# A change to a kernel

A Trainium2 kernel in Tile. Each change is traced through the code before it is run; then its result is given, and at the end why.

## The inputs

From the reference program:

~~~python
D_MODEL = 1024
BATCH = 1
SEQ = 1024
DEPTH = 2
DEC_BATCH = 1
DEC_SEQ = 512
PAST_LEN = 128
N_EVEN = (DEPTH + 1) // 2
N_ODD = DEPTH // 2
BLOCK = 128
ROPE_THETA = 10000.0
EPS = 1e-6
HEAD_DIM = 64
CONV_CH = D_MODEL // 2
CONV_WIDTH = 31
SWA_HEADS = (D_MODEL // 2) // HEAD_DIM
SWA_KV_HEADS = 2
WINDOW = 128
DIFF_HEADS = (D_MODEL // 2) // (2 * HEAD_DIM)
DIFF_WIDTH = DIFF_HEADS * 2 * HEAD_DIM
SSM_INNER = D_MODEL // 2
SSM_HEAD_DIM = 64
SSM_HEADS = SSM_INNER // SSM_HEAD_DIM
SSM_GROUPS = 2
SSM_STATE = 128
SSM_CONV = 5
SSM_CHUNK = 128
SSM_CONV_DIM = SSM_INNER + 2 * SSM_GROUPS * SSM_STATE
EVEN_SPLITS = (2 * CONV_CH, CONV_CH, SWA_HEADS * HEAD_DIM, SWA_KV_HEADS * HEAD_DIM,
               SWA_KV_HEADS * HEAD_DIM, SWA_HEADS * HEAD_DIM)
ODD_SPLITS = (DIFF_WIDTH, DIFF_WIDTH, DIFF_WIDTH, DIFF_WIDTH,
              SSM_INNER, SSM_CONV_DIM, SSM_HEADS, SSM_HEADS)
IN_EVEN = sum(EVEN_SPLITS)
IN_ODD = sum(ODD_SPLITS)
F32 = jnp.float32
~~~

The reference program's inputs, by name, type and shape:

~~~text
x_prompt: float32 [1, 1024, 1024]
x_sample: float32 [1, 512, 1024]
norm_g: float32 [2, 1024]
w_in0: float32 [1, 1024, 2816]
conv_w: float32 [1, 31, 512]
conv_b: float32 [1, 512]
conv_ln_g: float32 [1, 512]
conv_ln_b: float32 [1, 512]
sink: float32 [1, 8]
w_out0: float32 [1, 1024, 1024]
w_in1: float32 [1, 1024, 3600]
lambda_q1: float32 [1, 64]
lambda_k1: float32 [1, 64]
lambda_q2: float32 [1, 64]
lambda_k2: float32 [1, 64]
diff_norm_g: float32 [1, 128]
ssm_conv_w: float32 [1, 5, 1024]
ssm_conv_b: float32 [1, 1024]
dt_bias_f: float32 [1, 8]
dt_bias_b: float32 [1, 8]
a_log_f: float32 [1, 8]
a_log_b: float32 [1, 8]
d_skip: float32 [1, 8]
ssm_norm_g: float32 [1, 512]
w_out1: float32 [1, 1024, 1024]
final_norm_g: float32 [1024]
~~~

## The kernel

This version passes the check below. Parts that the changes do not touch are left out, as marked.

~~~python
import math
from contextlib import ExitStack, nullcontext
import numpy as np
import concourse.bass as bass
import concourse.tile as tile
from concourse import mybir
from concourse._compat import with_exitstack
F32 = mybir.dt.float32
F32R = mybir.dt.float32r
AF = mybir.ActivationFunctionType
ALU = mybir.AluOpType
AX = mybir.AxisListType
PSUM = bass.MemoryType.PSUM
DRAM = bass.MemoryType.DRAM
P = 128
DM = 1024
KT = DM // P
CH = 512
EPS = 1e-6
BIG = -1e30
LAM_INIT = 0.8 - 0.6 * math.exp(-0.3 * 1)
PC_G0, PC_G1, PC_GF, PC_CB, PC_LG, PC_LB = 0, 8, 16, 24, 28, 32
PC_CW = 36
PC_SB = PC_CW + 124
PC_SW = PC_SB + 8
PC_DG = PC_SW + 40
PC_SG = PC_DG + 1
PC_DTB = PC_SG + 4
PC_AL = PC_DTB + 1
NPRM = PC_AL + 1
RW_SINK, RW_DS, RW_LAM = 0, 8, 16
NROW = 16 + 256
PHASES = {
    "A1": (dict(cs=2, a=2, xs=1, fir=3, y6=5), dict(pjx=4, msx=1)),
    "A2": (dict(raw=2, v2=1, k4=3, v4=1, ct=4, ss=1, m2=1, sq=1, pT=5, pr=10, q6=2), dict(pjx=1, s1=3, trx=1)),
    "B1a": (dict(ct=10, ss=1, sq=1, dt=3, m2=3, a=3, y6=2), dict(pjx=4, msx=1)),
    "B1z": (dict(zr=2, zw=8, vw=8), dict(pjx=5)),
    "B1b": (dict(rk=2, lk=4, cs=2, p4=4, x3=2, bc=2, xd=2, y=2, t=1, nx=4, pb=1, yc=2, zt=1), dict(sg=1, msx=2, trx=1)),
    "B2": (dict(k4=4, v2=2, v4=2, q6=2, raw=2, pr=4, m2=2, sq=1, pT=3, ss=1, ct=2), dict(s1=2, trx=1)),
    "O1": (dict(sq=4, ct=16, ss=1, fin=16), dict(pjx=5)),
}
SHARED = dict(wr=3, e2=4, bcs=1)
BANKS = dict(pj=1, tr=1, ms=1)
@with_exitstack
def trunk_kernel(ctx, tc, x_p, x_s, xt_p, xt_s, w0, w1, wz, wdt, wo0, wo1, prm_d, row_d, cos_d, sin_d, cst_d, dlt_d, y_p, y_s):
    nc = tc.nc
    V, S, G, T_ = nc.vector, nc.scalar, nc.gpsimd, nc.tensor
    dma = nc.sync.dma_start
    def pool(name, bufs, **kw):
        return ctx.enter_context(tc.tile_pool(name=name, bufs=bufs, **kw))
    cp = pool("cp", 1)
    wp = pool("wp", 3)
    tp = pool("tp", 2)
    xp = pool("xp", 6)
    dp = pool("dp", 1, space=DRAM)
    pp = pool("pp", 1, space=PSUM)
    cnt = [0]
    def nm(s):
        cnt[0] += 1
        return f"{s}_{cnt[0]}"
    ph = {}
    def phase(name):
        if "stack" in ph:
            ph["stack"].close()
        st = ExitStack()
        if name is not None:
            ph["sb"], ph["ps"] = PHASES[name]
            kw = {} if not ph.get("on") else {"reuse_waits": "tile"}
            ph["on"] = True
            ph["sbp"] = {t: st.enter_context(tc.tile_pool(name=f"s{name}_{t}", bufs=1, **kw)) for t in ph["sb"]}
            ph["psp"] = {t: st.enter_context(tc.tile_pool(name=f"p{name}_{t}", bufs=1, space=PSUM, **kw))
                         for t in ph["ps"]}
        ph["stack"] = st
    def sb(tag, shape, dt=F32):
        if tag in SHARED:
            return wp.tile(list(shape), dt, tag=tag, name=nm(tag), bufs=SHARED[tag])
        return ph["sbp"][tag].tile(list(shape), dt, tag=tag, name=nm(tag), bufs=ph["sb"][tag])
    def pm(tag, shape=(P, CH)):
        extra = ph["ps"].get(tag + "x", 0)
        if extra:
            n = ph[tag] = (ph.get(tag, -1) + 1) % (BANKS[tag] + extra)
            if n >= BANKS[tag]:
                tag += "x"
        if tag in BANKS:
            return pp.tile(list(shape), F32, tag=tag, name=nm(tag), bufs=BANKS[tag])
        return ph["psp"][tag].tile(list(shape), F32, tag=tag, name=nm(tag), bufs=ph["ps"][tag])
    def x16():
        return xp.tile([P, KT, CH], F32R, tag="x16", name=nm("x16"))
    def tiny(n, tag, bufs=3):
        return tp.tile([P, n], F32, tag=tag, name=nm(tag), bufs=bufs)
    def const(shape, name, src=None, dt=F32):
        t = cp.tile(list(shape), dt, tag=name, name=name)
        if src is not None:
            dma(out=t, in_=src)
        return t
    def dram(shape, name, dt=F32):
        return dp.tile(list(shape), dt, tag=name, name=name)
    PAIR = (P, 2, CH)
    QUAD = (P, 4, P)
    HEADS = (P, 8, 64)
# ... lines 101 to 108 left out
    mhalf = const([P, 12], "mhalf")
    V.memset(mhalf, -0.5)
    SQ = [(x_p, y_p, 0, 2), (x_s, y_s, 2, 1)]
    XT = [xt_p, xt_s]
    CHUNKS = [(0, 0), (0, 1), (1, 0)]
    def xin(g):
        s, c = CHUNKS[g]
        return SQ[s][0].rearrange("(k p) t -> p k t", p=P)[:, :, c * CH:(c + 1) * CH]
    def yout(g):
        s, c = CHUNKS[g]
        return SQ[s][1].rearrange("(k p) t -> p k t", p=P)[:, :, c * CH:(c + 1) * CH]
    def pos(g):
        c = CHUNKS[g][1]
        return slice(c * CH, (c + 1) * CH)
    def tok(g):
        return slice(g * CH, (g + 1) * CH)
    TT = 3 * CH
    NBT = TT // P
    R = NBT * 8
    x1d = dram([P, KT, TT], "x1d")
    x2d = dram([P, KT, TT], "x2d")
    catd = [dram([P, KT, TT], f"cat{i}d") for i in range(2)]
    qd = [dram([4, P, TT], f"q{i}d") for i in range(2)]
    kd = [dram([1 if i == 0 else 4, P, TT], f"k{i}d") for i in range(2)]
    vd = [dram([1 if i == 0 else 4, P, NBT, P], f"v{i}d") for i in range(2)]
    gd = [dram([P, 4, TT], f"g{i}d") for i in range(3)]
    xbd = dram([P, NBT, 768], "xbd")
    bcd = dram([P, 4, TT], "bcd")
    pvd = dram([P, NBT, CH], "pvd")
    zd = dram([P, NBT, CH], "zd")
    acd = dram([2, 3, R, P], "acd")
    nld = dram([2, NBT * 2, 12, P], "nld")
    def rstd_of(ssq, n, scale, eps=None):
        v = tiny(12, "v")
        if eps is None:
            V.tensor_scalar(out=v[:, 0:n], in0=ssq, scalar1=scale, scalar2=EPS, op0=ALU.mult, op1=ALU.add)
        else:
            V.scalar_tensor_tensor(out=v[:, 0:n], in0=ssq, scalar=scale, in1=eps, op0=ALU.mult, op1=ALU.add)
        r = tiny(12, "r")
        G.tensor_tensor(out=r[:, 0:n], in0=v[:, 0:n], in1=mhalf[:, 0:n], op=ALU.pow)
        return r
    def tok_sum(slabs, n=4, tag="ms"):
        acc = pm(tag, (P, 12))[:, 0:n]
        for t in range(n):
            for i, sl in enumerate(slabs):
                T_.matmul(acc[:, t:t + 1], sl[:, t * P:(t + 1) * P], ones[:, 0:1],
                          start=(i == 0), stop=(i == len(slabs) - 1))
        return acc
    def tok_bcast(r, n=4, copy=True):
        bc = pm("ms", (P, n * P))
        for t in range(n):
            ph["last"] = T_.matmul(bc[:, t * P:(t + 1) * P], r[:, t:t + 1].to_broadcast([P, P]), ident,
                                   start=True, stop=True)
        if not copy:
            return bc
        o = sb("bcs", (P, n * P))
        S.activation(out=o, in_=bc, func=AF.Copy)
        return o
    def split_into(x, xh, xl, eng, g=None):
        if g is None:
            S.activation(out=xh, in_=x, func=AF.Copy)
            eng.tensor_tensor(out=xl, in0=x, in1=xh.bitcast(F32), op=ALU.subtract)
        else:
            S.activation(out=xh, in_=x, func=AF.Copy, scale=g)
            V.scalar_tensor_tensor(out=xl, in0=x, scalar=g, in1=xh.bitcast(F32), op0=ALU.mult, op1=ALU.subtract)
    def scaled(x, gcol, k, bc, n=2):
        for i in range(n):
            V.scalar_tensor_tensor(out=x[:, i, :], in0=x[:, i, :], scalar=prm[:, gcol + k + i:gcol + k + i + 1],
                                   in1=bc, op0=ALU.mult, op1=ALU.mult)
    def wide(tag="y6"):
        return sb(tag, (P, 3, CH)) if tag == "y6" else sb("a", (P, 3, CH + 30))[:, :, 0:CH]
    def tok_load(g):
        sq, c = CHUNKS[g]
        if g:
            slot = xp.tile([P, 4, DM], F32, tag="x16", name=nm("x16"))
        xt = []
        for t in range(4):
            if g:
                xt.append(slot[:, t, :])
            else:
                xt.append(sb("cs", (P, DM)) if t < 2 else
                          sb("a", (P, 3, CH + 30)).rearrange("p g t -> p (g t)")[:, 0:DM])
            dma(out=xt[t], in_=XT[sq][c * CH + t * P:c * CH + (t + 1) * P, :])
        return xt
    def tok_ssq(xt):
        ssq = tiny(12, "ssq")[:, 0:4]
        for t in range(4):
            S.activation(out=xt[t], in_=xt[t], func=AF.Square, accum_out=ssq[:, t:t + 1])
        return ssq
    def x_load(g, ks):
        x, n = [], 3
        for k in range(ks.start, ks.stop, n):
            m = min(n, ks.stop - k)
            t = wide("a" if g == 1 and k == 6 else "y6")[:, 0:m, :]
            dma(out=t, in_=xin(g)[:, k:k + m, :])
            x += [(t, k, m)]
        return x
    def norm_first(x, ssq, copy=True):
        bc = tok_bcast(rstd_of(ssq, 4, 1.0 / DM), 4, copy)
        gate_ins.append(ph["last"])
        xh, xl = x16(), x16()
        for t, k, n in x:
            for i in range(n):
                scaled(t[:, i:i + 1, :], PC_G0, k + i, bc, 1)
                split_into(t[:, i, :], xh[:, k + i, :], xl[:, k + i, :], G if (k + i) // 3 == 1 else V)
        return xh, xl
    gate_ins = []
    HK = KT // 2
    def load_w(src, n=P, order=(0, 1), early=False):
        r = {}
        for i in order:
            if early:
                raw = sb("xs", (P, HK, P))
                wh, wl = (sb("fir", (P, HK, P), F32R) for _ in range(2))
            else:
                raw = sb("wr", (P, HK, P))[:, :, 0:n]
                wh, wl = (wp.tile([P, HK, P], F32R, tag=tg, name=nm(tg))[:, :, 0:n] for tg in ("wh", "wl"))
            dma(out=raw, in_=src[:, HK * i:HK * i + HK, :])
            S.activation(out=wh, in_=raw, func=AF.Copy)
            G.tensor_tensor(out=wl, in0=raw, in1=wh.bitcast(F32), op=ALU.subtract)
            r[i] = (wh, wl)
        return r
    def proj(w, x, m=P, ks=tuple(range(KT)), after=None, k0=0):
        xh, xl = x
        acc = pm("pj")[0:m, 0:xh.shape[2]]
        if after is None:
            after, held = ph.get("hold"), ks[0:1]
        else:
            held = [k for k in ks if k >= k0]
        for k in ks:
            wh, wl = w[k // HK]
            kk = k % HK
            with nullcontext() if after is None or k not in held else tc.issue_after(after.ins):
                T_.matmul(acc, wh[:, kk, :], xh[:, k, :], start=(k == ks[0]), stop=False)
                T_.matmul(acc, wh[:, kk, :], xl[:, k, :], start=False, stop=False)
                T_.matmul(acc, wl[:, kk, :], xh[:, k, :], start=False, stop=(k == ks[-1]))
        return acc
    phase("A1")
    s = [tok_ssq(tok_load(0))]
    dma(out=prm, in_=prm_d)
    x = [x_load(0, range(0, 3))]
    dma(out=cst, in_=cst_d[:, 0:5, :])
    wg = load_w(w0[1], order=(0,))
    x[0] += x_load(0, range(3, 8))
    wg.update(load_w(w0[1], order=(1,)))
    wv = load_w(w0[0], order=(0,))
    wv.update(load_w(w0[0], order=(1,), early=True))
    xt = [tok_load(1)]
    x += [x_load(1, range(8))]
    xt += [tok_load(2)]
    s += [tok_ssq(xt[0])]
    xn = [norm_first(x[0], s[0], False), norm_first(x[1], s[1])]
    s += [tok_ssq(xt[1])]
    xn += [norm_first(x_load(2, range(8)), s[2])]
    w_first = wg, wv
    rows = const([P, 16], "rows", row_d[0, 0:16].partition_broadcast(P))
    cs_ = {}
    def load_cs():
        for n, src in (("cos", cos_d), ("sin", sin_d)):
            cs_[n] = sb("cs", (P, 1024))
            dma(out=cs_[n], in_=src)
    cr = const([P, 4, P], "cr", dt=F32R)
    ngt = sb("fir", (P, 3, P))
    dma(out=ngt, in_=cst_d[:, 5:8, :])
    V.tensor_copy(out=cr[:, 0, :], in_=ident)
    V.tensor_copy(out=cr[:, 1:4, :], in_=ngt)
    ident_r, neg_lo, neg_hi = cr[:, 0, :], cr[:, 1, :], cr[:, 3, :]
    cwh = const([P, 4, 32], "cwh")
    V.memset(cwh, 0.0)
    V.tensor_scalar(out=cwh[:, :, 0:31], in0=prm[:, PC_CW:PC_CW + 124].rearrange("p (j t) -> p j t", j=4), scalar1=0.5,
                    scalar2=None, op0=ALU.mult)
    cws = const([P, 4, 16], "cws")
    V.tensor_tensor(out=cws, in0=cwh[:, :, 0::2], in1=cwh[:, :, 1::2], op=ALU.add)
    cb2 = const([P, 4], "cb2")
    V.tensor_scalar(out=cb2, in0=prm[:, PC_CB:PC_CB + 4], scalar1=2.0, scalar2=None, op0=ALU.mult)
    dgs = const([P, 1], "dgs")
    V.tensor_scalar(out=dgs, in0=prm[:, PC_DG:PC_DG + 1], scalar1=1.0 - LAM_INIT, scalar2=None, op0=ALU.mult)
    dgh = const([P, 1], "dgh")
    V.tensor_scalar(out=dgh, in0=dgs, scalar1=0.5, scalar2=None, op0=ALU.mult)
    nsink = const([P, 8], "nsink")
    V.tensor_scalar(out=nsink, in0=rows[:, RW_SINK:RW_SINK + 8], scalar1=-1.0, scalar2=None, op0=ALU.mult)
    acoef = const([40, 1], "acoef")
    S.activation(out=acoef, in_=prm[0:40, PC_AL:PC_AL + 1], func=AF.Exp)
    V.tensor_scalar(out=acoef, in0=acoef, scalar1=-1.0, scalar2=None, op0=ALU.mult)
    lt0 = sb("fir", (P, 2, 2, 64))
    dma(out=lt0.rearrange("p a b d -> p (a b d)"), in_=row_d[0, RW_LAM:RW_LAM + 256].partition_broadcast(P))
    lpr = sb("fir", (P, 2, 64))
    V.tensor_tensor(out=lpr, in0=lt0[:, :, 0, :], in1=lt0[:, :, 1, :], op=ALU.mult)
    ls = const([P, 2], "ls")
    V.tensor_reduce(out=ls, in_=lpr, axis=AX.X, op=ALU.add)
    S.activation(out=ls, in_=ls, func=AF.Exp)
    nlam = const([P, 1], "nlam")
    V.tensor_tensor(out=nlam, in0=ls[:, 1:2], in1=ls[:, 0:1], op=ALU.subtract)
    V.tensor_scalar(out=nlam, in0=nlam, scalar1=-LAM_INIT, scalar2=None, op0=ALU.add)
    rk, lk, cyc = [], [], {"n": -1}
    def load_rk():
        t = sb("p4", (P, 768))[0:35]
        dma(out=t, in_=dlt_d)
        for i in range(4):
            if i < 2:
                r = sb("rk", (35, 8, P), F32R)
                for h in range(2):
                    V.tensor_copy(out=r[:, 4 * h:4 * h + 4, :], in_=t[:, 0:512].rearrange("p (a b) -> p a b", a=4))
                rk.append(r)
            l = sb("lk", (35, 2, P), F32R)
            V.tensor_copy(out=l, in_=t[:, 512:768].rearrange("p (a b) -> p a b", a=2))
            lk.append(l)
    def gate(acc, dst):
        t = sb("e2", (P, CH))
        S.activation(out=t, in_=acc, func=AF.Silu)
        dma(out=dst, in_=t)
    def gate2(acc, dst):
        t = sb("e2", (P, CH))
        S.activation(out=t, in_=acc, func=AF.Tanh, scale=0.5)
        V.scalar_tensor_tensor(out=t, in0=t, scalar=1.0, in1=acc, op0=ALU.add, op1=ALU.mult)
        dma(out=dst, in_=t)
    def rope(acc, scale, g, dst):
        cs = pos(g)
        r, rs = sb("e2", (P, CH)), sb("e2", (P, CH))
        S.activation(out=r, in_=acc, func=AF.Copy, scale=scale)
        for b in range(4):
            o = b ^ 1
            dma(out=rs[32 * b:32 * b + 32, :], in_=r[32 * o:32 * o + 32, :])
        V.tensor_tensor(out=r, in0=r, in1=cs_["cos"][:, cs], op=ALU.mult)
        G.tensor_tensor(out=rs, in0=rs, in1=cs_["sin"][:, cs], op=ALU.mult)
        V.tensor_tensor(out=r, in0=r, in1=rs, op=ALU.add)
        dma(out=dst[:, tok(g)], in_=r)
    def to_tok(src, n=4):
        pt = pm("tr", (P, n, P))
        for t in range(n):
            T_.transpose(pt[:, t, :], src[:, t * P:(t + 1) * P], ident)
        return pt
    def vproj(acc, g, dst):
        vt = sb("e2", (P, CH))
        S.activation(out=vt, in_=acc, func=AF.Copy)
        pt = to_tok(vt)
        vo = sb("e2", QUAD)
        S.activation(out=vo, in_=pt, func=AF.Copy)
        dma(out=dst[:, 4 * g:4 * g + 4, :], in_=vo)
    def each(w, fn):
        for g in range(3):
            fn(proj(w, xn[g]), g)
    def padded(pad):
        a = sb("a", (P, 3, CH + 2 * pad))
        for g, o in ((0, 0), (1, pad + CH), (2, 0), (2, pad + CH)):
            V.memset(a[:, g, o:o + pad], 0.0)
        return a
    def halo(a, pad):
        V.tensor_copy(out=a[:, 0, pad + CH:2 * pad + CH], in_=a[:, 1, pad:2 * pad])
        V.tensor_copy(out=a[:, 1, 0:pad], in_=a[:, 0, CH:CH + pad])
    GO = (2, 0, 1)
    cv, cvs = [], {}
    def glu_units(j):
        st_ = {}
        def one(g):
            if g == 0:
                st_["w"] = (load_w(w0[2 * j + 1]), load_w(w0[2 * j])) if j else w_first
                st_["a"] = padded(15)
            wg, wv = st_["w"]
            th = sb("e2", (P, CH))
            S.activation(out=th, in_=proj(wg, xn[g]), func=AF.Tanh, scale=0.5)
            V.scalar_tensor_tensor(out=st_["a"][:, g, 15:15 + CH], in0=th, scalar=1.0, in1=proj(wv, xn[g], after=gate_ins[g + 1] if j == 0 and g < 2 else None, k0=(2, 4, 0)[g]),
                                   op0=ALU.add, op1=ALU.mult)
        return st_, [lambda g=g: one(g) for g in range(3)]
    def conv_units(j, st_):
# ... lines 374 to 386 left out
        def taps(s0, s1):
            a, xs, f = st_["a"], st_["xs"], st_["f"]
            for t in range(s0, s1):
                V.scalar_tensor_tensor(out=f[0], in0=a[:, :, 2 * t + 1:2 * t + 512:2], scalar=cwh[:, j, 2 * t:2 * t + 1],
                                       in1=f[0], op0=ALU.mult, op1=ALU.add)
                if t < 15:
                    V.scalar_tensor_tensor(out=f[1], in0=a[:, :, 2 * t:2 * t + 513:2],
                                           scalar=cwh[:, j, 2 * t + 1:2 * t + 2], in1=f[1], op0=ALU.mult, op1=ALU.add)
                V.scalar_tensor_tensor(out=f[2], in0=xs[:, :, t:t + 256], scalar=cws[:, j, t:t + 1],
                                       in1=f[2], op0=ALU.mult, op1=ALU.add)
        def end():
            f = st_["f"]
            y = sb("y6", (P, 3, CH))
            V.tensor_tensor(out=y[:, :, 1::2], in0=f[0], in1=f[1][:, :, 1:257], op=ALU.add)
            V.tensor_tensor(out=f[0], in0=f[0], in1=f[1][:, :, 0:256], op=ALU.add)
            V.tensor_tensor(out=y[:, :, 0::2], in0=f[2], in1=f[0], op=ALU.subtract)
            cv.append(y)
            if j == 1:
                cvs["s"] = wide()
            if j:
                V.tensor_tensor(out=cvs["s"], in0=cv[0] if j == 1 else cvs["s"], in1=y, op=ALU.add)
        return [begin] + [lambda i=i: taps(i, i + 3) for i in range(1, 16, 3)] + [end]
    def conv_ln():
        sm = cvs["s"]
        for g in GO:
            mu = pm("ms")
            T_.matmul(mu, mean_w, sm[:, g, :], start=True, stop=True)
            for j in range(4):
                y = cv[j][:, g, :]
                V.tensor_tensor(out=y, in0=y, in1=mu, op=ALU.subtract)
                sq = sm[:, g, :] if j == 0 else sb("fir", (P, CH))
                S.activation(out=sq, in_=y, func=AF.Square)
                if j:
                    V.tensor_tensor(out=sm[:, g, :], in0=sm[:, g, :], in1=sq, op=ALU.add)
            bc = tok_bcast(rstd_of(tok_sum([sm[:, g, :]], 4, "tr"), 4, 1.0 / 512), 4, False)
            for j in range(4):
                y = cv[j][:, g, :]
# ... lines 424 to 428 left out
    def load_k(src, t0, T):
        kk = []
        for t in range(2):
            lr = slice(64 - 64 * t, 128 - 64 * t)
            raw = sb("raw", (P, T))
            for a in range(2):
                dma(out=raw[64 * a:64 * a + 64], in_=src[64 * t:64 * t + 64, t0:t0 + T])
            kt = sb("k4", (P, T), F32R)
            S.activation(out=kt, in_=raw, func=AF.Copy)
            G.tensor_tensor(out=kt[lr], in0=raw[lr], in1=kt[lr].bitcast(F32), op=ALU.subtract)
            kk.append(kt)
        return kk
    def load_q(n, srcs):
        raw = sb("raw", (P, 2, n))
        for t in range(2):
            for a in range(2):
                srcs(raw[64 * a:64 * a + 64, t], t)
        q = sb("q6", (P, 3, n), F32R)
        S.activation(out=q[:, 0:2], in_=raw, func=AF.Copy)
        for t in range(2):
            hr = slice(64 * t, 64 * t + 64)
            G.tensor_tensor(out=q[hr, 2], in0=raw[hr, t], in1=q[hr, t].bitcast(F32), op=ALU.subtract)
        return q
    def swa_units(s):
        _, _, g0, ncs = SQ[s]
        t0, T = g0 * CH, ncs * CH
        NB = T // P
        st_ = {}
        def start():
            st_["k"] = load_k(kd[0][0], t0, T)
            raw = sb("raw", (P, NB, 2, 64))
            dma(out=raw.rearrange("p b g d -> p b (g d)"), in_=vd[0][0, :, t0 // P:t0 // P + NB, :])
            vt = sb(f"v{NB // 2}", (P, NB, 2, P), F32R)
            S.activation(out=vt[:, :, :, 0:64], in_=raw, func=AF.Copy)
            G.tensor_tensor(out=vt[:, :, :, 64:128], in0=raw, in1=vt[:, :, :, 0:64].bitcast(F32), op=ALU.subtract)
            st_["v"] = vt
            fetch_q(0)
        def fetch_q(b):
            tq = slice(t0 + b * P, t0 + (b + 1) * P)
            q = load_q(CH, lambda d, t: dma(out=d.rearrange("p (j t) -> p j t", j=4),
                                            in_=qd[0][:, 64 * t:64 * t + 64, tq].rearrange("j p t -> p j t")))
            st_["q", b] = q.rearrange("p g (j t) -> p g j t", j=4)
        def scores(b, g):
            kk = st_["k"]
            k0, k1 = max(b - 1, 0), min(b + 2, NB)
            nk = k1 - k0
            if g == 1 and b + 1 < NB:
                fetch_q(b + 1)
            q = st_["q", b]
            nmx, den = tiny(4, "nmx"), tiny(4, "den")
            hr, hs = slice(64 * g, 64 * g + 64), slice(4 * g, 4 * g + 4)
            prs = st_[b, g] = []
            for j in range(4):
                o = pm("s1")[:, 0:nk * P]
                ph["seen"] = T_.matmul(o, q[:, g, j, :], kk[g][:, k0 * P:k1 * P], start=True, stop=False)
                T_.matmul(o, q[hr, 2, j, :], kk[g][hr, k0 * P:k1 * P], start=False, stop=False)
                T_.matmul(o.rearrange("p (b c) -> p b c", c=P), ident_r, cr[:, (1 if k0 < b else 2):(4 if k1 > b + 1 else 3), :],
                          start=False, stop=True)
                mx = nmx[:, j:j + 1]
                V.tensor_reduce(out=mx, in_=o, axis=AX.X, op=ALU.max, negate=True)
                V.tensor_tensor(out=mx, in0=mx, in1=nsink[:, 4 * g + j:4 * g + j + 1], op=ALU.min)
                pr = sb("pr", (P, 384))[:, 0:nk * P]
                S.activation(out=pr, in_=o, func=AF.Exp, bias=mx, accum_out=den[:, j:j + 1])
                prs.append(pr)
            es = tiny(4, "es")
            V.tensor_tensor(out=es, in0=nmx, in1=rows[:, RW_SINK + 4 * g:RW_SINK + 4 * g + 4], op=ALU.add)
            S.activation(out=es, in_=es, func=AF.Exp)
# ... lines 496 to 500 left out
        def values(b, g):
            vtok, prs = st_["v"], st_[b, g]
            k0, k1 = max(b - 1, 0), min(b + 2, NB)
            nk = k1 - k0
            hr = slice(64 * g, 64 * g + 64)
# ... lines 506 to 509 left out
            for kb in range(nk):
# ... lines 511 to 514 left out
                split_into(pt, ph_, pl_, V)
                T_.matmul(oacc, vtok[:, k0 + kb, g, :], ph_, start=(kb == 0), stop=False)
                T_.matmul(oacc, vtok[:, k0 + kb, g, :], pl_, start=False, stop=(kb == nk - 1))
            S.activation(out=ot[hr], in_=oacc[hr], func=AF.Copy)
            V.tensor_tensor(out=ot[hr], in0=ot[hr], in1=oacc[64 - 64 * g:128 - 64 * g], op=ALU.add)
            if g:
                dma(out=catd[0][:, 4:8, t0 + b * P:t0 + (b + 1) * P], in_=ot)
        def unit(i):
            if i < 2 * NB:
                scores(i // 2, i % 2)
            if i:
                values((i - 1) // 2, (i - 1) % 2)
            if i == 2 * NB - 1:
                values(i // 2, i % 2)
        return [start] + [lambda i=i: unit(i) for i in range(2 * NB)]
    KO = {4: tuple(range(8)), 0: (4, 5, 6, 7, 0, 1, 2, 3)}
    def cat_units(st_, cat, gts, g, gcol=None, skip=()):
        def one(k, first):
            if first:
                st_["c"] = x16(), x16()
            xh, xl = st_["c"]
            t = sb("ct", (P, CH))
            dma(out=t, in_=cat[:, k, tok(g)])
            if k in gts:
                u = sb("ct", (P, CH))
                dma(out=u, in_=gts[k][:, k % 4, tok(g)])
                V.scalar_tensor_tensor(out=t, in0=t, scalar=0.5, in1=u, op0=ALU.mult, op1=ALU.mult)
            gk = None if gcol is None or k < 4 else prm[:, gcol + k - 4:gcol + k - 3]
            split_into(t, xh[:, k, :], xl[:, k, :], V if k % 3 else G, gk)
        ks = KO[0 if gcol else 4]
        return [lambda k=k: one(k, k == ks[0]) for k in ks if k not in skip]
    def out_units(wo, load, res, spill, g, k0, keep=False):
        st_ = {"t": []}
        def tile_(j):
            w = load_w(wo[j], P, (0, 1) if k0 else (1, 0))
            rt = sb("ct" if keep and j >= 3 else "e2", (P, CH))
            dma(out=rt, in_=res(g, j))
            V.tensor_tensor(out=rt, in0=proj(w, st_["c"], P, KO[k0]), in1=rt, op=ALU.add)
            if keep:
                st_["t"].append(rt)
            else:
                dma(out=spill[:, j, tok(g)], in_=rt)
            if j == 0:
                st_["ss"] = sb("ss", (P, CH))
                S.activation(out=st_["ss"], in_=rt, func=AF.Square)
            else:
                sq = sb("sq", (P, CH))
                S.activation(out=sq, in_=rt, func=AF.Square)
                V.tensor_tensor(out=st_["ss"], in0=st_["ss"], in1=sq, op=ALU.add)
        return st_, load(st_), [lambda j=j: tile_(j) for j in range(KT)]
    def out_norm(st_, spill, g, gcol, last):
        bc = tok_bcast(rstd_of(tok_sum([st_["ss"]]), 4, 1.0 / DM), 4, False)
        if not last:
            xh, xl = x16(), x16()
        for k in range(KT):
            if st_["t"]:
                t = st_["t"][k]
            else:
                t = sb("ct", (P, CH))
# ... lines 574 to 579 left out
        if not last:
            xn[g] = (xh, xl)
    def keep_w(src, st_, j):
        if j % 2 == 0:
            st_["b"] = xp.tile([P, KT, 4, P], F32R, tag="x16", name=nm("x16"))
        st_[j] = {}
        for i in (0, 1):
            raw = sb("wr", (P, HK, P))
            dma(out=raw, in_=src[:, HK * i:HK * i + HK, :])
            a, b = (st_["b"][:, HK * i:HK * i + HK, 2 * (j % 2) + v, :] for v in range(2))
            split_into(raw, a, b, G if i else V)
            st_[j][i] = a, b
    def out_last(wo, w, x, res, g, gcol, k0):
        n = CH // 2
        xh, xl = x
        for h in range(2):
            ts = slice(h * n, h * n + n)
            fin, ss = [], None
            for j in range(KT):
                if j not in w:
                    keep_w(wo[j], w, j)
# ... lines 601 to 603 left out
                V.tensor_tensor(out=rt, in0=acc, in1=rt, op=ALU.add)
                fin.append(rt)
                sq = sb("sq", (P, n))
                S.activation(out=sq, in_=rt, func=AF.Square)
                if ss is None:
                    ss = sq
                elif j < KT - 1:
                    V.tensor_tensor(out=ss, in0=ss, in1=sq, op=ALU.add)
            bc = tok_bcast(rstd_of(tok_sum([ss, sq], 2), 2, 1.0 / DM), 2, False)
            for k in range(KT):
                V.scalar_tensor_tensor(out=fin[k], in0=fin[k], scalar=prm[:, gcol + k:gcol + k + 1], in1=bc,
                                       op0=ALU.mult, op1=ALU.mult)
                dma(out=yout(g)[:, k, ts], in_=fin[k])
    def xbc(j):
        w = load_w(w1[j])
        a = padded(2)
        for g in GO:
            S.activation(out=a[:, g, 2:2 + CH], in_=proj(w, xn[g]), func=AF.Copy)
        halo(a, 2)
        acc = sb("y6", (P, 3, CH))
        wc = PC_SW + 5 * j
        V.tensor_scalar(out=acc, in0=a[:, :, 0:CH], scalar1=prm[:, wc:wc + 1],
# ... lines 626 to 629 left out
        S.activation(out=acc, in_=acc, func=AF.Silu)
# ... lines 631 to 638 left out
    def tok_units(n, evac):
        hi, lo = [], []
        def start():
            for i in range(4):
                raw = sb("zr", (P, 2, CH))
                dma(out=raw, in_=wz[n, :, 2 * i:2 * i + 2, :])
                h, l = (sb("zv"[n] + "w", (P, 2, CH), F32R) for _ in range(2))
                for a in range(2):
                    split_into(raw[:, a, :], h[:, a, :], l[:, a, :], V if a else G)
                    hi.append(h[:, a, :])
                    lo.append(l[:, a, :])
        def one(g, t):
            xh, xl = xn[g]
            ts = slice(t * P, (t + 1) * P)
            acc = pm("pj")
            for k in range(KT):
                T_.matmul(acc, xh[:, k, ts], hi[k], start=(k == 0), stop=False)
                T_.matmul(acc, xh[:, k, ts], lo[k], start=False, stop=False)
                T_.matmul(acc, xl[:, k, ts], hi[k], start=False, stop=(k == KT - 1))
            evac(acc, 4 * g + t)
        return [start] + [lambda g=g, t=t: one(g, t) for g in GO for t in range(4)]
    def v_evac(acc, b):
        vo = sb("e2", (P, CH))
        S.activation(out=vo, in_=acc, func=AF.Copy)
        dma(out=vd[1][:, :, b, :].rearrange("h p d -> p h d"), in_=vo.rearrange("p (h d) -> p h d", h=4))
    a_t = cp.tile([P, 2, NBT, 8], F32, tag="a_t", name="a_t")
    d_t = cp.tile([P, 2, NBT, 8], F32, tag="d_t", name="d_t")
    ed = cp.tile([P, 2, 3, NBT, 8], F32, tag="ed", name="ed")
    def dtproj():
        wd = load_w(wdt, 40)
        xb, e, u = (sb("dt", (P, 3, CH))[0:40] for _ in range(3))
        for g in GO:
            V.tensor_scalar(out=xb[:, g, :], in0=proj(wd, xn[g], 40), scalar1=prm[0:40, PC_DTB:PC_DTB + 1], scalar2=None,
                            op0=ALU.add)
        V.scalar_tensor_tensor(out=e, in0=xb, scalar=-1.0, in1=xb, op0=ALU.mult, op1=ALU.max)
        S.activation(out=e, in_=e, func=AF.Exp, scale=-1.0)
        V.tensor_scalar(out=u, in0=e, scalar1=1.0, scalar2=None, op0=ALU.add)
        V.scalar_tensor_tensor(out=e, in0=u, scalar=-1.0, in1=e, op0=ALU.add, op1=ALU.subtract)
        S.activation(out=u, in_=u, func=AF.Ln)
        V.tensor_tensor(out=u, in0=u, in1=e, op=ALU.subtract)
        V.scalar_tensor_tensor(out=u, in0=xb, scalar=0.0, in1=u, op0=ALU.max, op1=ALU.add)
        V.tensor_scalar(out=e, in0=u, scalar1=acoef, scalar2=None, op0=ALU.mult)
# ... lines 681 to 692 left out
        V.tensor_tensor(out=ed[:, :, 1], in0=ed[:, :, 1], in1=d_t, op=ALU.mult)
# ... lines 694 to 711 left out
    def bch(a):
        return a.unsqueeze(2).to_broadcast([P, 8, 64])
    def ssd_units(s):
# ... lines 715 to 717 left out
        def load_x(b):
            t = sb("x3", (P, 768))
            dma(out=t, in_=xbd[:, b0 + b, :])
            return t
        def state(xb, b, f):
# ... lines 723 to 729 left out
            nx = sb("nx", HEADS)
            if st_["prev"] is None:
                V.tensor_copy(out=nx, in_=acc)
            else:
# ... lines 734 to 736 left out
        def back(b):
            if b == NB - 1:
                st_["prev"] = None
            state(load_x(b), b, 1)
            dma(out=pvd[:, b0 + b - 1, :], in_=st_["prev"].rearrange("p h d -> p (h d)"))
        def main(b):
# ... lines 743 to 749 left out
            for f in range(2):
# ... lines 751 to 755 left out
                for h in range(2):
                    o = sg[:, 4 * h:4 * h + 4, :]
                    T_.matmul(o, lk[c][:, h, :], r[:, 4 * h:4 * h + 4, :], start=True, stop=False)
                    T_.matmul(o, ident_r, (neg_lo if f == 0 else neg_hi).unsqueeze(1).to_broadcast([P, 4, P]),
                              start=False, stop=True)
                e = sb("p4", (P, 8, P))
                S.activation(out=e, in_=sg, func=AF.Exp)
                es.append(e)
            V.tensor_tensor(out=es[0], in0=es[0], in1=es[1], op=ALU.add)
            cb = pm("tr", (P, 2, P))
# ... lines 766 to 780 left out
            for f in range(2):
                if prevs[f] is None:
                    continue
                yo = pm("ms", HEADS)
# ... lines 785 to 795 left out
            V.tensor_tensor(out=yf, in0=yf, in1=z, op=ALU.mult)
            ssq = tiny(12, "ssq")[:, 0:1]
            S.activation(out=z, in_=yf, func=AF.Square, accum_out=ssq)
            r = rstd_of(ssq, 1, 1.0 / 512)
            V.tensor_scalar(out=yf, in0=yf, scalar1=r[:, 0:1], scalar2=None, op0=ALU.mult)
            pt = to_tok(yf)
# ... lines 802 to 805 left out
    def diff_kv(s, h):
        _, _, g0, ncs = SQ[s]
        t0, T = g0 * CH, ncs * CH
        NB = T // P
        vt = sb(f"v{NB // 2}", (P, NB, P))
        kk = load_k(kd[1][h], t0, T)
        dma(out=vt, in_=vd[1][h, :, t0 // P:t0 // P + NB, :])
        return kk, vt
    def diff_q(g, h):
        return load_q(CH, lambda d, t: dma(out=d, in_=qd[1][h, 64 * t:64 * t + 64, tok(g)]))
    df = {"end": []}
    def diff_end():
        for o, h, g in df["end"]:
            pt = to_tok(o.rearrange("p c d -> p (c d)"))
            if h == 3 and g < 2:
                xh, xl = so[g][0]["c"]
                u = sb("ct", (P, CH))
                dma(out=u, in_=gd[2][:, h, tok(g)])
                V.scalar_tensor_tensor(out=u, in0=pt.rearrange("p c q -> p (c q)"), scalar=dgh, in1=u, op0=ALU.mult,
                                       op1=ALU.mult)
                split_into(u, xh[:, h, :], xl[:, h, :], V)
                continue
            S.activation(out=o.rearrange("p c d -> p (c d)"), in_=pt.rearrange("p c q -> p (c q)"), func=AF.Copy, scale=dgs)
            dma(out=catd[1][:, h, tok(g)], in_=o.rearrange("p c d -> p (c d)"))
        df["end"] = []
    def diff_fetch(s, h, c):
        if c == 0:
            df["kv", s, h] = diff_kv(s, h)
        df["q", s, h, c] = diff_q(SQ[s][2] + c, h)
    def diff_units(s, h, after):
        _, _, g0, ncs = SQ[s]
        NB = 4 * ncs
        st_ = {}
        def block(b):
            if b % 4 == 1:
                if b // 4 + 1 < ncs:
                    diff_fetch(s, h, b // 4 + 1)
                elif after is not None:
                    diff_fetch(*after, 0)
            kk, vtok = df["kv", s, h]
            q = df["q", s, h, b // 4]
            if b % 4 == 0:
                st_["o"], st_["e"], st_["s"] = sb("m2", QUAD), tiny(4, "e4"), tiny(4, "s4")
            qs = slice((b % 4) * P, (b % 4 + 1) * P)
            nmx, den = tiny(2, "nmx2"), tiny(2, "den2")
            prs, o = [], None
            for t in range(2):
# ... lines 853 to 855 left out
                for kc in range(ncs):
                    ks = slice(kc * CH, (kc + 1) * CH)
                    d = o[:, kc if ncs > 1 else t, :]
                    ph["seen"] = T_.matmul(d, q[:, t, qs], kk[t][:, ks], start=True, stop=False)
                    T_.matmul(d, q[hr, 2, qs], kk[t][hr, ks], start=False, stop=True)
                if ncs > 1:
                    V.tensor_reduce(out=nmx[:, t:t + 1], in_=o, axis=AX.XY, op=ALU.max, negate=True)
                elif t:
                    V.tensor_reduce(out=nmx, in_=o, axis=AX.X, op=ALU.max, negate=True)
                if ncs > 1 or t:
                    for u in ((t,) if ncs > 1 else (0, 1)):
                        pr = sb("pr", (P, ncs, CH))
                        S.activation(out=pr, in_=o if ncs > 1 else o[:, u:u + 1, :], func=AF.Exp, bias=nmx[:, u:u + 1],
                                     accum_out=den[:, u:u + 1])
                        prs.append(pr)
            V.tensor_scalar(out=st_["e"][:, b % 4:b % 4 + 1], in0=den[:, 0:1], scalar1=den[:, 0:1], scalar2=EPS,
                            op0=ALU.mult, op1=ALU.mult)
# ... lines 873 to 884 left out
            o, c = st_["o"], b % 4
            S.activation(out=o[:, c, :], in_=oacc, func=AF.Square, accum_out=st_["s"][:, c:c + 1])
            S.activation(out=o[:, c, :], in_=oacc, func=AF.Copy)
            if c == 3:
                r = rstd_of(st_["s"], 4, 1.0 / P, st_["e"])
                G.tensor_tensor(out=o, in0=o, in1=r[:, 0:4].unsqueeze(2).to_broadcast([P, 4, P]), op=ALU.mult)
                df["end"].append((o, h, g0 + b // 4))
        def unit(b):
            block(b)
            if b % 4 == 2:
                diff_end()
        return [lambda b=b: unit(b) for b in range(NB)]
    def merge(a, f):
        na, nf, j = len(a), len(f), 0
        for i, u in enumerate(a):
            u()
            while j < nf and (j + 1) * na <= (i + 1) * nf:
                f[j]()
                j += 1
        for u in f[j:]:
            u()
    def spread(a, groups, hold=None):
        at = [[] for _ in range(len(a) + 1)]
        for f, p0, p1 in groups:
            for i, u in enumerate(f):
                at[min(len(a), p0 + i * (p1 - p0) // len(f))].append(u)
        seen = []
        for i, u in enumerate(a):
            run(at[i])
            u()
            seen.append(ph.get("seen"))
            ph["hold"] = seen[-1 - hold] if hold is not None and len(seen) > hold else None
        run(at[-1])
        ph["hold"] = None
    def tile_units(i, w, fn, order=(2, 0, 1)):
        st_ = {}
        def one(g):
            if g == order[0]:
                st_["w"] = load_w(w[i])
            fn(proj(st_["w"], xn[g]), g)
        return [lambda g=g: one(g) for g in order]
    N3 = (0, 1, 2)
    def kqv0(i):
        if i == 0:
            return tile_units(8, w0, lambda acc, g: rope(acc, 1.0, g, kd[0][0]), N3)
        if i == 1:
            return tile_units(9, w0, lambda acc, g: vproj(acc, g, vd[0][0]), N3)
        return tile_units(8 + i, w0, lambda acc, g: rope(acc, 0.125, g, qd[0][i - 2]), N3)
    def ag(j):
        return tile_units(18 + j, w0, lambda acc, g: gate2(acc, gd[0][:, j, tok(g)]), N3)
    def bg(j, order=N3):
        return tile_units(14 + j, w0, lambda acc, g: gate2(acc, gd[1][:, j, tok(g)]), order)
    def run(us):
        for u in us:
            u()
    gl = [glu_units(j) for j in range(4)]
    cu = [conv_units(j, gl[j][0]) for j in range(4)]
    run(gl[0][1])
    load_cs()
    q = [kqv0(i) for i in range(6)]
    merge(gl[1][1] + q[0], cu[0])
    merge(gl[2][1] + q[1], cu[1])
    merge(gl[3][1] + q[2], cu[2])
    merge(q[3] + q[4] + q[5], cu[3])
    conv_ln()
    run(ag(0) + ag(1))
    phase("A2")
    res0 = lambda g, j: xin(g)[:, j, :]
    so = [out_units(wo0, lambda st_, g=g: cat_units(st_, catd[0], {k: gd[k // 4] for k in range(8)}, g), res0, x1d, g, 4) for g in range(3)]
    uS, uP = swa_units(1), swa_units(0)
    merge(uS + uP[:3], ag(2) + ag(3) + bg(0) + bg(1) + bg(2, (2,)) + bg(3, (2,)))
    f, c = bg(2, (0, 1)) + bg(3, (0, 1)), so[2][1]
    merge(uP[3:10], c[0:2] + f[0:1] + c[2:4] + f[1:2] + c[4:6] + f[2:3] + c[6:] + f[3:])
    run(so[0][1])
    spread(uP[10:], [(so[2][2], 2, 7)], 2)
    out_norm(so[2][0], x1d, 2, PC_G1, False)
    phase("B1a")
    run(so[0][2])
    run(so[1][1])
    out_norm(so[0][0], x1d, 0, PC_G1, False)
    run(so[1][2])
    out_norm(so[1][0], x1d, 1, PC_G1, False)
    dtproj()
    for j in range(8):
        xbc(j)
    def kq1(h):
        return (tile_units(8 + 2 * h, w1, lambda acc, g: rope(acc, 1.0, g, kd[1][h]))
                + tile_units(9 + 2 * h, w1, lambda acc, g: rope(acc, 0.125, g, qd[1][h])))
    def cg(h):
        return tile_units(16 + h, w1, lambda acc, g: gate2(acc, gd[2][:, h, tok(g)]))
    phase("B1z")
    zu, vu = tok_units(0, lambda acc, b: gate(acc, zd[:, b, :])), tok_units(1, v_evac)
    run(zu[:6] + vu[:1] + zu[6:] + vu[1:])
    phase("B1b")
    load_cs()
    load_rk()
    sS, sP = ssd_units(1), ssd_units(0)
    units = []
    for i in range(0, 16):
        units += sP[i:i + 1] + (sS[i // 2:i // 2 + 1] if i % 2 == 0 else [])
    fl = kq1(0) + kq1(1) + kq1(2) + kq1(3)
    merge(units[:14], fl[:4])
    merge(units[14:], fl[4:])
    phase("B2")
    res1 = lambda g, j: x1d[:, j, tok(g)]
    so = [out_units(wo1, lambda st_, g=g: cat_units(st_, catd[1], {k: gd[2] for k in range(4)}, g, PC_SG, (3,) if g < 2 else ()), res1, x2d, g, 0, g == 0) for g in range(3)]
    dS = [u for h in range(4) for u in diff_units(1, h, (1, h + 1) if h < 3 else (0, 0))]
    dP = [u for h in range(4) for u in diff_units(0, h, (0, h + 1) if h < 3 else None)]
    diff_fetch(1, 0, 0)
    spread(dS + dP, [
        (cg(0) + cg(1), 3, 16),
        (cg(2) + cg(3), 17, 32),
        (so[2][1], 32, 36), (so[2][2], 36, 48), (so[0][1], 40, 44), (so[1][1][:4], 43, 47), (so[0][2][:3], 47, 48)])
    diff_end()
    out_norm(so[2][0], x2d, 2, PC_GF, True)
    phase("O1")
    run(so[1][1][4:])
    w = {}
    run(so[0][2][3:4])
    for j in range(4):
        so[0][2][4 + j]()
        keep_w(wo1[j], w, j)
    out_norm(so[0][0], x2d, 0, PC_GF, True)
    out_last(wo1, w, so[1][0]["c"], res1, 1, PC_GF, 0)
    phase(None)
def _tiles(w, cols):
    n = len(cols) // 128
    a = np.asarray(w)[:, cols].reshape(8, 128, n, 128)
    return np.ascontiguousarray(a.transpose(2, 1, 0, 3))
def _cols(v):
    return np.asarray(v).reshape(-1, 128).T
def _rope_tables():
    inv = (np.float32(1.0) / np.power(np.float32(10000.0), np.arange(0, 64, 2, dtype=np.float32) / np.float32(64)))
    f = np.arange(1024, dtype=np.float32)[:, None] * inv.astype(np.float32)[None, :]
    c, s = np.cos(f.astype(np.float64)).T, np.sin(f.astype(np.float64)).T
    cos = np.concatenate([c, c, c, c], axis=0).astype(np.float32)
    sin = np.concatenate([-s, s, -s, s], axis=0).astype(np.float32)
    return np.ascontiguousarray(cos), np.ascontiguousarray(sin)
def _consts():
    i = np.arange(128)
    r, c = i[:, None], i[None, :]
    big = np.float32(BIG)
    m = [r == c, r <= c, r > c, r >= c, r < c]
    m = [a.astype(np.float32) for a in m]
    m.append(np.where(c < r, big, np.float32(0)))
    m.append(np.zeros_like(m[-1]))
    m.append(np.where(c > r, big, np.float32(0)))
    return np.ascontiguousarray(np.stack(m, axis=1).astype(np.float32))
def _delta():
    d = np.zeros((35, 6, 128), np.float32)
    for i in range(3):
        for h in range(4):
            d[4 * i + h, h] = 1.0
    d[32:35, 4:6] = 1.0
    return np.ascontiguousarray(d.reshape(35, 768))
def kernel(**inputs):
    import concourse.bacc as _bacc
    from concourse.bass_utils import run_bass_kernel_spmd as _run
    inp = {k: np.asarray(v) for k, v in inputs.items()}
    ar = np.arange
    w_in0, w_in1 = inp["w_in0"][0], inp["w_in1"][0]
    o_ag, o_q, o_k, o_v, o_bg = 1024, 1536, 2048, 2176, 2304
    hp = np.concatenate([np.concatenate([64 * j + ar(64), 64 * (4 + j) + ar(64)]) for j in range(4)])
    c0 = []
    for j in range(4):
        c0 += [128 * j + ar(128), 512 + 128 * j + ar(128)]
    c0 += [o_k + ar(128), o_v + ar(128), o_q + hp, o_bg + hp, o_ag + ar(512)]
    c1 = [2560 + ar(1024)]
    for h in range(4):
        c1 += [512 + 128 * h + ar(128), 128 * h + ar(128)]
    c1 += [1536 + ar(512)]
    w_dt = np.zeros((128, 8, 40), np.float32)
    for f in range(2):
        w_dt[:, :, 32 * f:32 * f + 8] = w_in1[:, 3584 + 8 * f:3592 + 8 * f].reshape(8, 128, 8).transpose(1, 0, 2)
    wo0 = inp["w_out0"][0][np.concatenate([ar(512), 512 + hp])]
    wo1 = inp["w_out1"][0]
    prm = np.zeros((128, NPRM), np.float32)
    prm[:, PC_G0:PC_G0 + 8] = _cols(inp["norm_g"][0])
    prm[:, PC_G1:PC_G1 + 8] = _cols(inp["norm_g"][1])
    prm[:, PC_GF:PC_GF + 8] = _cols(inp["final_norm_g"])
    prm[:, PC_CB:PC_CB + 4] = _cols(inp["conv_b"][0])
# ... lines 1066 to 1097 left out
    }
    nc = _bacc.Bacc("TRN2", target_bir_lowering=False, num_devices=1, dynamic_dma_scratch_size=4096)
    args = [nc.dram_tensor(k, v.shape, mybir.dt.from_np(v.dtype), kind="ExternalInput").ap() for k, v in arrays.items()]
    for k, n in (("out_p", 1024), ("out_s", 512)):
        args.append(nc.dram_tensor(k, (1024, n), F32, kind="ExternalOutput").ap())
    with tile.TileContext(nc, schedule_with_timeline_sim=True) as tc:
        trunk_kernel(tc, *args)
    r = _run(nc, [arrays], core_ids=[0]).results[0]
    return (np.ascontiguousarray(r["out_p"].T)[None], np.ascontiguousarray(r["out_s"].T)[None])
~~~

## The check

Each version is built for the chip and then run in the instruction-level simulator with its race detector on. The run must end, and the outputs must be finite and agree with the reference within bounds. A version can fail by a data race, a semaphore race, a deadlock, NaN or inf, wrong values, a read of memory that it has not written, or a refusal by the build. The simulator fills memory that was never written with NaN and refuses most reads of bytes that still belong to an earlier tile. Tile gives a tile its slot at its first write; tiles of one tag take their slots in the order in which the code first writes them, while other ready work may be reordered; a deadlock over slots is found when the kernel is built. The race detector takes semaphore waits and drains, with what follows from them, as order. Queue order serves between TensorE's matmuls and transposes, except in the row-tile case below; on another engine it does not order a compute instruction's write after an earlier compute instruction's read, whatever the distance. It also counts as data races, when nothing orders them, two engines on one PSUM bank and 32-partition quadrant, reads included; two matmuls from different row tiles of one tiling mode into one bank and quadrant; and two Pool instructions in which different Q7 cores both read or both write the same 16 partitions, the cores being counted from each operand's start partition. A wait on an engine's compute instruction covers its earlier compute instructions. Most reads of SBUF or PSUM bytes last written under another tensor's name are refused, padding included.

## Change 1, to the kernel above

~~~diff
--- before.py
+++ after.py
@@ -984,7 +984,8 @@
         units += sP[i:i + 1] + (sS[i // 2:i // 2 + 1] if i % 2 == 0 else [])
     fl = kq1(0) + kq1(1) + kq1(2) + kq1(3)
     merge(units[:14], fl[:4])
-    merge(units[14:], fl[4:])
+    c = cg(0)
+    merge(units[14:], fl[4:20] + c[:1] + fl[20:22] + c[1:2] + fl[22:])
     phase("B2")
     res1 = lambda g, j: x1d[:, j, tok(g)]
     so = [out_units(wo1, lambda st_, g=g: cat_units(st_, catd[1], {k: gd[2] for k in range(4)}, g, PC_SG, (3,) if g < 2 else ()), res1, x2d, g, 0, g == 0) for g in range(3)]
@@ -992,7 +993,7 @@
     dP = [u for h in range(4) for u in diff_units(0, h, (0, h + 1) if h < 3 else None)]
     diff_fetch(1, 0, 0)
     spread(dS + dP, [
-        (cg(0) + cg(1), 3, 16),
+        (c[2:] + cg(1), 3, 16),
         (cg(2) + cg(3), 17, 32),
         (so[2][1], 32, 36), (so[2][2], 36, 48), (so[0][1], 40, 44), (so[1][1][:4], 43, 47), (so[0][2][:3], 47, 48)])
     diff_end()
~~~

### Trace

1. The hunks, in order.
 - Hunk 1, phase B1b: `c = cg(0)` builds three closures (g = 2, 0, 1). `merge(units[14:], fl[4:20] + c[:1] + fl[20:22] + c[1:2] + fl[22:])` puts two of them in B1b. Touched: tags `wr`, `wh`, `wl`, `e2`, PSUM `pj`, DRAM `gd[2][:, 0, :]`.
 - Hunk 2, phase B2: `(cg(0) + cg(1), 3, 16)` becomes `(c[2:] + cg(1), 3, 16)`, four units instead of six.

2. Lists. `kq1(h)` holds 3 + 3 units, so `fl` has 24. `fl[4:20]` is 16 units, then c0 (g=2), `fl[20:22]`, c1 (g=0), `fl[22:]` (2 units): 22 in all. No unit is dropped or repeated: c0, c1 in B1b, c2 (g=1) in B2.

3. The weight lifetime inside a split tile. `fl[18:21]` is the k projection of head 3 (order 2, 0, 1) and `fl[21:24]` its q projection. The emitted order is fl18, fl19, c0, fl20, fl21, c1, fl22, fl23, then c2 in B2. `load_w` runs at first units: fl18 loads K3, c0 loads C, fl21 loads Q3, and cg(1) follows c2. Does a later load steal a slot still to be read?

4. Slots: `wp = pool("wp", 3)`, and `wh`, `wl` pass no `bufs`, so each tag has 3 slots. Each load takes two `wh` and two `wl` (i = 0, 1). K3 takes two slots, C takes two: four tiles on three slots. C's i=0 tile takes the free third slot (after Q2's release), and C's i=1 tile must reuse the slot of K3's first half. K3's first half is read last by fl20, proj g=1.

5. Is that a cycle? fl20 is emitted after c0. C half 1 waits for the release of K3 half 0, which depends on all accessors, including the matmuls of fl20. c0's matmuls for k = 4..7 need C half 1. fl20's matmuls are later on TensorE than c0's in program order; its `pj` PSUM tile also follows c0's `pj` tile.

6. PSUM: B1b has `dict(sg=1, msx=2, trx=1)`, no `pjx`, so `pm("pj")` uses `BANKS["pj"]` = 1 bank. c0's `acc` is first written by its k=0 matmul with C half 0, which is ready from the third slot. fl20's `acc` needs the bank released, which happens after c0's last matmul and its evacuation in `gate2`. Tiles of one tag are first written in code order, so fl20 cannot take `pj` before c0.
 c0's last matmuls need C half 1, which needs K3 half 0 released, which needs fl20's matmuls, which need `pj`, which needs c0 finished. The cycle closes if K3 half 0 is indeed the tile in the way.

7. Could three slots leave room otherwise? The question is whether any third tile is free twice. Live at c0: K3 half 0 and half 1 (both read by fl20, since `ks` runs over all 8 k with `w[k // HK]`). Only one slot remains for C, which needs two `wh` tiles, both read by c0. Two held plus two needed is four against three, whatever the rotation. The same count holds for `wl`.

8. Is proj's half order a way out? `KO`-style reordering is not passed here: `fn(proj(st_["w"], xn[g]), g)` uses the default `ks`, all eight in one accumulation, so c0 always needs both halves.

9. Does existing code interleave two live weight sets the same way? `merge(gl[1][1] + q[0], cu[0])` mixes projections with convolutions that load no weights. `glu_units` loads wg and wv, four tiles. For j > 0, wg's proj at g=0 is emitted after `load_w(w0[2 * j])`, and wg is needed through g=2: that is four `wh` tiles held at once. With `wp` at 3 this would not fit in passing code.

10. That count must be resolved. `wp.tile([P, HK, P], F32R, tag=tg, ...)` has no bufs, and `wp = pool("wp", 3)` gives 3. In `glu_units`, wg half 0, 1 and wv half 0, 1 are all read at g = 0, 1, 2, so four live tiles are required. In the first phase `early=True` moves wv half 1 to `fir`, consistent with three `wh` slots there; for j = 1..3 no early applies. 
11. Correction to steps 6, 7 and 9. With three slots, j = 1 would stop at wv half 1: its slot frees only after wg's g=2 matmuls, which follow g=0's use of wv half 1. No reordering escapes that, and this kernel builds and runs. The three-slot count is therefore not the effective capacity; the printed lines do not show how the fourth is provided. The demonstrated capacity is four `wh` and four `wl` live at once.

12. Recount against four. At c0: K3 (2) + C (2) = 4. After fl20 K3 is done; fl21 loads Q3: C + Q3 = 4. After fl23: C alone; c2, then cg(1) loads with C finished. The peak never exceeds glu's four, so the cycle of step 6 does not close.

13. PSUM: each unit takes `pj` and evacuates it in `gate2` before the next unit's first write. One bank serves B1b's rope units already, in the same pattern of matmul group then reader.

14. Phase crossing: `st_["w"]` lives in `wp`, opened outside `phase`, so closing B1b's pools leaves C intact for c2. `e2` is also in `wp`; `gate2` takes one of 4 slots and stores it.

15. Data: `xn[0..2]` are read by the neighbouring `fl` units with the same `proj`. `gd[2][:, 0, tok(g)]` is still written once for each g. Its reader, `cat_units` at positions 32 and later, follows c2 at position 3. `spread` gives 3, 6, 9, 12 for the four units, before `(cg(2) + cg(3), 17, 32)`.

16. `ph["hold"]` is None here: the A2 `spread` resets it, and `merge` never sets it, so no added edge binds these matmuls. `main`, `state` and `block` are partly left out; the moved units share `ms` or `tr` with none of them.

17. Weighing: the riskiest new access is C's second half while K3 lives. It closes on `glu_units`, whose `load_w(w0[2 * j + 1]), load_w(w0[2 * j])` needs the same four tiles. A slot deadlock is the remaining danger, because the printed `pool("wp", 3)` does not itself account for that capacity. The forecast is a pass.

Verdict before the run: it passes the check (chance of passing: 63 in 100).

### Result

The version deadlocked.

~~~text
DeadlockException: Deadlock detected!
Tile wh_1835_10181 (needed by I-10184, InstActivation from kernel.py::227) is waiting for a slot of tag 'wh' of pool 'wp' (bufs=3); all of that tag's slots are held by wh_1797_10012, wh_1800_10018, wh_1832_10175.
Tile wr_1955_10807 (needed by I-10810, InstDMACopy from kernel.py::226) is waiting for a slot of tag 'wr' of pool 'wp' (bufs=3); all of that tag's slots are held by wr_1834_10180, wr_1842_10251, wr_1845_10257.
Tile ct_2336_12428 (needed by I-12429, InstDMACopy from kernel.py::537) is waiting for a slot of tag 'ct' of pool 'sB2_ct' (bufs=2); all of that tag's slots are held by ct_2320_12370, ct_2321_12374.
Tile x16_2318_12368 (needed by I-12372, InstActivation from kernel.py::172) is waiting for a slot of tag 'x16' of pool 'xp' (bufs=6); all of that tag's slots are held by x16_1015_5465, x16_1016_5466, x16_1119_5971, x16_1120_5972, x16_1205_6378, x16_1206_6379.
Tile pj_1839_10215 (needed by I-10216, InstMatmult from kernel.py::242) is waiting for a slot of tag 'pj' of pool 'pp' (bufs=1); all of that tag's slots are held by pj_1837_10186.
Tile raw_1881_10532 (needed by I-10533, InstDMACopy from kernel.py::815) is waiting for a slot of tag 'raw' of pool 'sB2_raw' (bufs=2); all of that tag's slots are held by raw_1877_10519, raw_1879_10525.
Tile v4_2275_12192 (needed by I-12205, InstDMACopy from kernel.py::812) is waiting for a slot of tag 'v4' of pool 'sB2_v4' (bufs=2); all of that tag's slots are held by v4_2042_11169, v4_2152_11626.
If the tiles on a line above must be live at the same time, raise bufs= for their tag or give some of them another tag.
  line 1104, in kernel: with tile.TileContext(nc, schedule_with_timeline_sim=True) as tc:
~~~

## Trying a fix

Step 7 found it: K3's halves wh_1797 and wh_1800 plus C's wh_1832 fill bufs=3 against wh_1835, while pj_1839 waits behind pj_1837 as in step 6. The c[1:2] placement repeats it with Q3. Both C units must follow fl's last unit.

~~~diff
--- before.py
+++ after.py
@@ -986,5 +986,5 @@
     merge(units[:14], fl[:4])
     c = cg(0)
-    merge(units[14:], fl[4:20] + c[:1] + fl[20:22] + c[1:2] + fl[22:])
+    merge(units[14:], fl[4:] + c[:2])
     phase("B2")
     res1 = lambda g, j: x1d[:, j, tok(g)]
~~~

K3, Q3 and C now follow one another, so each load's second half reuses a slot whose readers were all emitted earlier. Two units of cg(0) stay in B1b, and c2 reads C in B2 before cg(1) loads. The remaining risk is C held across the phase change: the pool wp stays open, and diff_fetch and diff_units take no weight slot in their printed lines. A pass is likely. Chance of passing: 91 in 100.

The patched version passed the check.

The run confirms that adjacent units build and pass; the second cycle was not run alone, and the patched version was not run on a chip. That second cycle would not come from the `c[1:2]` placement, as the try says: `fl[21]` loads Q3 while C, loaded before it, is held until `c[2:]`, wherever `c[1:2]` stands. The patch cures the fault for the check. Two `cg(0)` units stay in B1b, but their interleaving with `fl[20:24]` is given up. A fourth slot for both `wh` and `wl` is another place to mend; whether space allows it is not shown.

## Why change 1 failed

Where a phase has one `pj` slot, a unit that opens its accumulator must be able to get every weight half it reads without waiting for a later unit that needs the same slot. The rule comes from the slot counts, the first-write order and the deadlock message.

Before the change, `merge(units[14:], fl[4:])` and `(cg(0) + cg(1), 3, 16)` kept each set's three units adjacent, so a new load waited only on earlier units.

On a chip. The build stops while the instructions are being ordered, so no program exists and nothing reaches a chip.

The trace in hindsight. Steps 4 to 7 derived the reported cycle. Step 11 withdrew it: "No reordering escapes that", and so "The three-slot count is therefore not the effective capacity". That was assumed from `glu_units` passing, without counting its accumulators. Steps 9 and 10 had already claimed, falsely, that `glu_units` must hold four `wh` tiles at once, and step 17 rested the forecast on that claim.

A1 has `pjx=4`, so with `BANKS` `pj=1` there are five. At j = 1, the gate and value accumulators of g = 0 and 1 take four, the two value ones stalled half-way. The gate accumulator of g = 2 takes the fifth and completes. Both gate halves are then released, and the second value half gets its slot. Three `wh` slots suffice there because five `pj` slots let the gate projections run ahead; B1b has one.

Step 12's capacity of four is therefore false, and so is its conclusion that the cycle of step 6 does not close. Step 13 noticed the single bank but tested only its evacuation, not a stalled group holding it. Step 12 also cleared `fl[21]`: its second half would wait on the `cg(0)` weights, held until `c[2:]` in B2, which likely makes a second cycle (not run alone). The patched version has neither: no other weight set is loaded between `c[:2]` and `c[2:]`. Its pass also bears out step 14, that C may live across the phase change.

To carry over. When a unit with its own weights is moved between units sharing another weight set, count the weight slots and the accumulator slots of that phase together. Before using passing code as proof of capacity, compare the accumulator count of its phase.
